# A change to a kernel

A Trainium2 kernel in raw Bass. Each change is traced through the code before it is run; then its result is given, and at the end why.

## The inputs

From the reference program:

~~~python
D_MODEL = 1024
BATCH = 1
SEQ = 256
DEPTH = 2
N_BRANCH = 4
HEAD_DIM = 64
BRANCH_WIDTH = D_MODEL // N_BRANCH
N_HEADS = BRANCH_WIDTH // HEAD_DIM
NORM_EPS = 1e-6
RW_DECAY_LORA = 64
RW_AAA_LORA = 64
RW_GATE_LORA = 128
RW_DECAY_SCALE = 0.606531
RW_LN_EPS = 64e-5
SB_BLOCK = 128
RET_CHUNK = 128
RET_GN_EPS = 1e-5
ROPE_BASE = 10000.0
CONV_WIDTH = 31
CONV_LN_EPS = 1e-5
D_FF = 2816
N_EXPERTS = 8
TOP_K = 2
D_FF_EXPERT = 1408
MOE_BLOCK = 256
RW_IN = 3 * BRANCH_WIDTH + RW_DECAY_LORA + RW_AAA_LORA + RW_GATE_LORA
SB_IN = 3 * BRANCH_WIDTH
RET_IN = 4 * BRANCH_WIDTH
CONV_IN = 2 * BRANCH_WIDTH
N_IN = RW_IN + SB_IN + RET_IN + CONV_IN
MIX_SPLITS = [RW_IN, RW_IN + SB_IN, RW_IN + SB_IN + RET_IN]
RW_SPLITS = [BRANCH_WIDTH, 2 * BRANCH_WIDTH, 3 * BRANCH_WIDTH,
             3 * BRANCH_WIDTH + RW_DECAY_LORA, 3 * BRANCH_WIDTH + RW_DECAY_LORA + RW_AAA_LORA]
DEPTH_2 = 1
N_HEADS_2 = 8
N_KV_GROUPS = 2
GROUP_SIZE = N_HEADS_2 // N_KV_GROUPS
CMP_STRIDE = 16
def setup_inputs(seed=0):
    out = dict(first_inputs(seed))
    for name, value in second_inputs(seed + 1).items():
        if name != "x":
            out[name + "_2"] = value
    return out
def setup_inputs(seed=0):
    import zlib
    import numpy as np
    out = dict(_drawn_inputs(seed))
    spreads = {}
    factors = {'rw_w2': 3.013,
     'rw_k_k': 15.136,
     'rw_ln_b': 8.0,
     'sb_q_norm': 3.072,
     'sb_k_norm': 2.737,
     'conv_b': 7.087,
     'conv_ln_b': 8.0,
     'q_norm_gain_2': 8.0,
     'k_norm_gain_2': 8.0,
     'cmp_b1_2': 8.0,
     'lru_ba_2': 64.0,
     'lru_bx_2': 45.236,
     'rel_bias_2': 5.845}
    for name, (base, spread) in spreads.items():
        noise = np.random.default_rng([zlib.crc32(name.encode()), seed]).standard_normal(out[name].shape)
        drawn = base * np.exp(spread * noise) if base else spread * noise
        out[name] = __import__('jax').numpy.asarray(drawn.astype(out[name].dtype))
    for name, factor in factors.items():
        out[name] = (out[name] * factor).astype(out[name].dtype)
    return out
~~~

## The kernel

This version passes the check below. Parts that the changes do not touch are left out, as marked.

~~~python
import concourse.bass as bass
import numpy as np
from concourse import mybir
F32 = mybir.dt.float32
U32 = mybir.dt.uint32
I32 = mybir.dt.int32
F32R = mybir.dt.float32r
ALU = mybir.AluOpType
ACT = mybir.ActivationFunctionType
AX = mybir.AxisListType
P = 128
T = 256
TT2 = T // P
D = 1024
KD = D // P
LAYERS = 2
RING = 11
# ... lines 18 to 25 left out
TAPS = 31
# ... lines 27 to 35 left out
EXPERTS = 8
CAP = 96
GROUPS = 6
# ... lines 39 to 41 left out
SEC_AT = MOE_AT + EXPERTS * EXP_BLOCKS
# ... lines 43 to 46 left out
NC = T // 16 - 1
VEC = 2 * T - 1
PCOL = {}
# ... lines 50 to 54 left out
    PCOL[_name] = (_at, _at + _n)
    _at += _n
PN = _at
PMAIN = PCOL["lora"][0]
# ... lines 59 to 74 left out
EPS_COL = {"norm": 0, "sbq": 1, "rwln": 2, "gn": 3, "one": 4}
def constants():
    c = np.zeros((P, CN), np.float32)
    def put(name, a):
        s, e = CCOL[name]
        c[:a.shape[0], s:e] = a.reshape(a.shape[0], e - s)
# ... lines 81 to 94 left out
    put("cos", np.tile(np.cos(ang.astype(np.float64)), (4, 1)).astype(np.float32))
    put("sin", np.tile(np.sin(ang.astype(np.float64)), (4, 1)).astype(np.float32))
# ... lines 97 to 102 left out
    put("negones", -np.ones((P, P), np.float32))
    same = i[:, None] // CH == i[None, :] // CH
    before = (same & (i[:, None] < i[None, :])).astype(np.float32)
    upto = (same & (i[:, None] <= i[None, :])).astype(np.float32)
    put("grams", np.stack([-before, upto, before, upto], 1))
# ... lines 108 to 114 stand in the diff
PARAMS2_AT = 29120
class Plan:
    def __init__(self, nc, known):
        self.sem = {e: nc.alloc_semaphore(f"{e}_steps") for e in ("pe", "act", "dve", "pool", "sp")}
        self.count = dict.fromkeys(self.sem, 0)
# ... lines 120 to 122 left out
    def done(self, engine, name=None, by=1):
        self.count[engine] += by
        if name:
            assert (self.section, name) not in self.steps, name
            self.steps[self.section, name] = (engine, self.count[engine])
        return self.sem[engine], by
    def after(self, name, section=None):
        engine, n = self.known[section or self.section, name] if self.known is not None else ("pe", 1)
        return self.sem[engine], n
def program(nc, dram, known):
    plan = Plan(nc, known)
    after, done = plan.after, plan.done
    blk_in = [nc.alloc_semaphore(f"block_in_slot{s}") for s in range(RING)]
    blk_used = nc.alloc_semaphore("blocks_used")
    sb = lambda name, *dims: nc.alloc_sbuf_tensor(name, [P, int(np.prod(dims))], F32)[:, :]
# ... lines 138 to 145 left out
    wt = sb("expert_weights", 2, 8).rearrange("p (a e) -> p a e", a=2)
    parts = nc.alloc_sbuf_tensor("dense_parts", [P, 1], I32)[:, :]
    params = sb("mixer_params", LAYERS, PMAIN).rearrange("p (l n) -> p l n", l=LAYERS)
    router_gain = sb("router_times_gain", KD, EXPERTS).rearrange("p (k e) -> p k e", k=KD)
    token_rms = sb("token_rms_reciprocals", TT2)
    arena_at = -(-nc.sbuf_base // 32) * 32
    arena = sb("arena", 56152 - (RING + HIS) * D - CN - 3 * KD * T - LAYERS * PMAIN - KD * EXPERTS - TT2)
    banks = {n: nc.alloc_psum_tensor(f"bank_{n}", [P, 512], F32)[:, :] for n in ("P0", "P1", "Z0", "Z1", "O", "C", "Y", "X")}
    def col(src, table, name, i=0, n=None):
        s, e = table[name]
        return src[:, s + i:(s + i + n) if n else e]
    C = lambda name, i=0, n=None: col(cst, CCOL, name, i, n)
    eps = lambda name: C("eps", EPS_COL[name], 1)
    ident = C("ident")
    env = dict(nc=nc, plan=plan, after=after, done=done, blk_in=blk_in, blk_used=blk_used, ring=ring, cst=cst, x=x, params=params, router_gain=router_gain, token_rms=token_rms,
               ring_lo=ring_lo, w_hi=w_hi, h_hi=h_hi, h_lo=h_lo, wt=wt, parts=parts, arena=arena, arena_at=arena_at, banks=banks, C=C, eps=eps, ident=ident, dram=dram, col=col)
    loop_sems = {}
    def sem(name, section=None):
        name = f"{section or plan.section}_{name}"
        if name not in loop_sems:
            loop_sems[name] = nc.alloc_semaphore(name)
        return loop_sems[name]
    env.update(sem=sem)
    routing, experts = gathered_sections(env)
    run_sections(env, load=load_section(env), mix0=mix_section(env, 0), dense=dense_section(env),
                 mix1=mix_section(env, 1), routing=routing)
    n_parts = nc.values_load(parts[0:1, :], min_val=0, max_val=EXPERTS)
    with nc.If(n_parts > 0):
        run_sections(env, overflow=overflow_section(env))
        nc.all_engine_barrier()
    run_sections(env, moe=experts, second=second_section(env))
# ... lines 177 to 193 left out
    def cut(*dims):
        n = int(np.prod(dims))
        a = env["arena"][:, at[0]:at[0] + n]
        at[0] += n
        assert at[0] <= env["arena"].shape[1], at[0]
        if len(dims) == 2:
            a = a.rearrange("p (a b) -> p a b", a=dims[0])
        elif len(dims) == 3:
            a = a.rearrange("p (a b c) -> p a b c", a=dims[0], b=dims[1])
        elif len(dims) == 4:
            a = a.rearrange("p (a b c d) -> p a b c d", a=dims[0], b=dims[1], c=dims[2])
        elif len(dims) == 5:
            a = a.rearrange("p (a b c d e) -> p a b c d e", a=dims[0], b=dims[1], c=dims[2], d=dims[3])
        return a
    cut.at = at
    return cut
def rounded(env, cut, name, a, n):
    start = -(-cut.at[0] // 8) * 8
    cut.at[0] = start + a * n
    assert cut.at[0] <= env["arena"].shape[1]
    t = env["nc"].alloc_sbuf_tensor_at(name, [P, a * n], F32R, offset=env["arena_at"] + 4 * start)
    return t[:, :].rearrange("p (a n) -> p a n", a=a)
# ... lines 216 to 218 left out
    return pe.matmul(out, lo, x_hi, start=False, stop=stop, skip_group_check=True)
# ... lines 220 to 224 left out
class Blocks:
    def __init__(self, env, pe, first, slots=None):
        self.env, self.pe, self.first, self.n, self.unreleased, self.splits = env, pe, first, 0, 0, 0
# ... lines 228 to 233 left out
    def col(self):
        return self.next().rearrange("p (k n) -> p k n", k=KD)
    def split(self, k=KD):
        slot, part = (self.first + self.n) % RING, self.splits % len(self.slots)
        self.n += 1
        self.splits += 1
        self.pe.wait_ge(self.env["sem"]("blocks_lo_parts_written"), self.splits)
# ... lines 241 to 252 left out
    def two_tiles(self, bank, x_hi, x_lo, ready):
        weights = [self.split(), self.split()]
# ... lines 255 to 272 left out
    def __init__(self, env, a, first, blocks, section=None, slots=None, raw=0):
        self.raw = raw
        self.slots = slots or env["w_hi"]
        self.env, self.a, self.first, self.blocks, self.n = env, a, first, blocks, 0
        self.done = env["sem"]("blocks_hi_parts_written", section)
    def upto(self, count):
        env, a = self.env, self.a
        for i in range(self.n, min(count - self.raw, len(self.blocks))):
            n = self.first + self.blocks[i]
            slot = n % RING
            a.wait_ge(env["blk_in"][slot], (n // RING + 1) * 16)
            if i >= len(self.slots):
                a.wait_ge(env["blk_used"], self.first + self.blocks[i - len(self.slots)] + 1)
            elif self.first:
                a.wait_ge(env["blk_used"], self.first)
            a.activation(self.slots[i % len(self.slots)], env["ring"][:, slot, :], ACT.Copy)\
             .then_inc(self.done, 1)
            self.n = i + 1
class LoParts:
    def __init__(self, env, v, first, blocks, section=None, slots=None, raw=0):
        self.raw = raw
        self.slots = slots or env["w_hi"]
        self.env, self.v, self.first, self.blocks, self.n = env, v, first, blocks, 0
        self.hi_done = env["sem"]("blocks_hi_parts_written", section)
        self.done = env["sem"]("blocks_lo_parts_written", section)
    def upto(self, count):
        env, v = self.env, self.v
        for i in range(self.n, min(count - self.raw, len(self.blocks))):
            slot = (self.first + self.blocks[i]) % RING
            v.wait_ge(self.hi_done, i + 1)
            v.tensor_tensor(env["ring_lo"][:, slot, :], env["ring"][:, slot, :], self.slots[i % len(self.slots)].bitcast(F32),
                            ALU.subtract).then_inc(self.done, 1)
            self.n = i + 1
# ... lines 306 to 310 left out
    after, done, ident, C = env["after"], env["done"], env["ident"], env["C"]
    cut = carver(env)
    cut.at[0] = SPARE_AT
# ... lines 314 to 317 left out
        for half in range(2):
            sp.dma_start(xin[:, :, half * 512:(half + 1) * 512],
                         dram["x"].rearrange("o (a p) d -> p (o a) d", p=P)[:, :, half * 512:(half + 1) * 512])\
              .then_inc(env["sem"](f"x_half{half}_in"), 16)
        sp.dma_start(env["params"][:, 0, :], dram["params"][0][:, 0:PMAIN]).then_inc(env["sem"]("params_0_in"), 16)
        load_blocks(env, sp, 0, RING)
        sp.dma_start(env["cst"][:, early:CN], dram["consts"][:, early:CN]).then_inc(env["sem"]("late_constants_in"), 16)
        sp.dma_start(env["params"][:, 1, :], dram["params"][1][:, 0:PMAIN]).then_inc(env["sem"]("params_1_in"), 16)
    def tensor(pe):
        pe.wait_ge(env["sem"]("early_constants_in"), 16)
        for k in range(KD):
            if k % 4 == 0:
                pe.wait_ge(env["sem"](f"x_half{k // 4}_in"), 16)
# ... lines 331 to 341 left out
    return dict(sync=sync, tensor=tensor, vector=vector)
def mix_section(env, layer):
    nc, dram, x, banks, h_hi, h_lo = (env[n] for n in ("nc", "dram", "x", "banks", "h_hi", "h_lo"))
    after, done, C, eps, ident, col, plan = (env[n] for n in ("after", "done", "C", "eps", "ident", "col", "plan"))
    first = MIX1_AT if layer else 0
    P0, P1, Z0, Z1, BO, BC, BY, BX = (banks[n] for n in ("P0", "P1", "Z0", "Z1", "O", "C", "Y", "X"))
    pair = lambda b: b.rearrange("p (j t) -> p j t", j=2)
    quad = lambda b: b.rearrange("p (j t) -> p j t", j=4)
    cut = carver(env)
    prm = env["params"][:, layer]
    R = lambda name, i=0, n=1: col(prm, PCOL, name, i, n)
    merged = cut(KD, T)
    gates = cut(2, KD, T)
# ... lines 355 to 366 left out
    cut.at[0] = region_at
# ... lines 368 to 371 left out
    cut.at[0] = max(cut.at[0], region_end)
# ... lines 373 to 383 left out
    cut.at[0] = SPARE_AT
# ... lines 385 to 390 left out
    S = rflat[:, 0:256].rearrange("p (a j n) -> p a j n", a=2, j=2)
# ... lines 392 to 396 left out
    xg = gates[:, 0]
    sqx2 = gates[:, 0]
    if layer == 0:
        env.update(dense_squares=sqx2, dense_xg=gates[:, 1], dense_rms=az[:, 0:T])
# ... lines 401 to 404 left out
        sp.dma_start(lora, dram["params"][layer][:, PMAIN:PN]).then_inc(env["sem"]("lora_weights_in"), 16)
        load_blocks(env, sp, first if layer else RING, first + MIX_BLOCKS)
    def gpsimd(g):
        if layer:
            g.wait_ge(*after("h2_lo_3", "mix0"))
        g.memset(praw[:, :, 0:1], 0.0).then_inc(*done("pool", "praw_zeroed"))
        if layer == 0:
            g.memset(KR, 0.0).then_inc(*done("pool"))
        g.memset(BK, 0.0).then_inc(*done("pool"))
        g.memset(u[:, :, 0:PAD], 0.0).then_inc(*done("pool", "zeroed"))
        for i in range(1, len(CONV)):
            j = CONV[i][0]
            g.wait_ge(*after(f"scaled_{i}"))
            if CONV[i] == (0, DVE_TAPS):
                g.wait_ge(*after("first_taps"))
            if i > 1:
                g.wait_ge(*after(f"tap_{i - 1}"))
            g.tensor_tensor(acc[:, j, :], acc[:, j, :], scaled[:, i % SCALED, :], ALU.add).then_inc(*done("pool", f"tap_{i}"))
    def tensor(pe):
        blocks = Blocks(env, pe, first)
        def project(bank, j, name=None):
# ... lines 426 to 478 left out
        pe.wait_ge(env["sem"]("lora_weights_in"), 16)
# ... lines 480 to 490 left out
            pe.wait_ge(env["sem"]("late_constants_in", "load"), 16)
# ... lines 492 to 776 left out
        def link(ins, name=None):
            ins.then_inc(*done("act", name))
            a.wait_ge(plan.sem["act"], plan.count["act"])
# ... lines 780 to 783 left out
            a.wait_ge(env["sem"]("early_constants_in", "load"), 16)
# ... lines 785 to 789 left out
                a.wait_ge(env["sem"](f"params_{layer}_in", "load"), 16)
# ... lines 791 to 834 left out
        act(eP, cumL, ACT.Exp, scale=-RW_SCALE)
        act(eN, cumL, ACT.Exp, scale=RW_SCALE)
# ... lines 837 to 977 left out
    def vector(v):
        def link(ins, name=None):
            ins.then_inc(*done("dve", name))
            v.wait_ge(plan.sem["dve"], plan.count["dve"])
        tt = lambda out, a0, a1, op, name=None: link(v.tensor_tensor(out, a0, a1, op), name)
        ts = lambda out, a0, s1, s2, op0, op1=None, name=None: link(
            v.tensor_scalar(out, a0, s1, s2, op0) if op1 is None else v.tensor_scalar(out, a0, s1, s2, op0, op1), name)
        stt = lambda out, a0, s, a1, op0, op1, name=None: link(
            v.scalar_tensor_tensor(out=out, in0=a0, scalar=s, in1=a1, op0=op0, op1=op1), name)
        MUL, ADD, SUB, MAX = ALU.mult, ALU.add, ALU.subtract, ALU.max
        lo = LoParts(env, v, first, MIX_SPLIT, raw=RAW)
# ... lines 989 to 992 left out
        def normed(gain, name, between=None):
# ... lines 994 to 1005 left out
        v.wait_ge(env["sem"](f"params_{layer}_in", "load"), 16)
# ... lines 1007 to 1036 left out
            v.wait_ge(env["sem"]("late_constants_in", "load"), 16)
# ... lines 1038 to 1080 left out
        def sb_norm(name, i):
            rms, raw = (sbqn, sbq) if name == "sbq" else (sbkn, sbk)
# ... lines 1083 to 1090 left out
        for raw, out, bank, swap, name in ((rq, rqr, BO, "swap_q", "rot_q"), (rkk, rkr, BC, "swap_k", "rot_k")):
# ... lines 1092 to 1281 left out
    return dict(sync=sync, gpsimd=gpsimd, tensor=tensor, scalar=scalar, vector=vector)
# ... lines 1283 to 1291 left out
def gathered_sections(env):
    x, wt, parts, banks, rg, rt = (env[n] for n in ("x", "wt", "parts", "banks", "router_gain", "token_rms"))
    after, done, C, eps, ident, col, plan = (env[n] for n in ("after", "done", "C", "eps", "ident", "col", "plan"))
    P0, P1, Z0, Z1, BO, BC, BY, BX = (banks[n] for n in ("P0", "P1", "Z0", "Z1", "O", "C", "Y", "X"))
    QUAD = 4
    wide = lambda g: 256 if g < GROUPS - 1 else 128
    group_banks = (P0, P1)
    x_banks = (BO, BC, Z0, Z1)
    gain = lambda k: col(env["params"][:, 1], PCOL, "norm_ffn", k, 1)
# ... lines 1301 to 1311 stand in the diff
    hE = [rounded(env, cut, f"gathered_{part}", EXPERTS * KD, CAP).rearrange("p (e k) s -> p e k s", k=KD)
          for part in ("hi", "lo")]
    sl, hid = cut(2, 256), cut(2, 256)
    hid_hi, hid_lo = (rounded(env, cut, f"expert_hidden_{part}", 4, CAP).rearrange("p (g i) s -> p g i s", g=2)
                      for part in ("hi", "lo"))
    y_hi, y_lo = (rounded(env, cut, f"expert_output_{part}", 1, D)[:, 0, :] for part in ("hi", "lo"))
# ... lines 1318 to 1324 stand in the diff
    slots = env["w_hi"] + [htm[i][:, a, :] for i in range(2) for a in range(TT2)]
    tm_bank = lambda a, half: (BO, BC, BY, BX)[2 * a + half]
    env["tm_bank"] = tm_bank
    gather_banks = (Z0, Z1, BO, BY, P0, P1, BC, BX)
    BLOCK_LEAD = 3
    def routing_sync(sp):
        sp.wait_ge(*after("x_3", "dense"))
        sp.wait_ge(*after("sbk_n", "mix1"))
        sp.dma_start(prm2, env["dram"]["params2"]).then_inc(env["sem"]("params2_in"), 16)
        load_blocks(env, sp, MOE_AT, MOE_AT + RING)
# ... lines 1335 to 1342 stand in the diff
        def logits(q):
            for k in (2 * q, 2 * q + 1):
                for a in range(TT2):
                    mm = pe.matmul(Z1[:, a * 8:(a + 1) * 8], x[:, k, a * P:(a + 1) * P], rg[:, k, :], start=(k + a == 0),
                                   stop=(k == KD - 1), skip_group_check=True)
# ... lines 1348 to 1357 left out
        pe.wait_ge(*after("router_gain", "mix1"))
        for q in range(4):
            pe.wait_ge(*after(f"x_{q}", "mix1"))
            logits(q)
# ... lines 1362 to 1386 stand in the diff
            v.wait_ge(plan.sem["dve"], plan.count["dve"])
        tt = lambda out, a0, a1, op, name=None: link(v.tensor_tensor(out, a0, a1, op), name)
        ts = lambda out, a0, s1, s2, op0, op1=None, name=None: link(
            v.tensor_scalar(out, a0, s1, s2, op0) if op1 is None else v.tensor_scalar(out, a0, s1, s2, op0, op1), name)
        stt = lambda out, a0, s, a1, op0, op1, name=None: link(
            v.scalar_tensor_tensor(out=out, in0=a0, scalar=s, in1=a1, op0=op0, op1=op1), name)
        MUL, ADD, SUB, MAX = ALU.mult, ALU.add, ALU.subtract, ALU.max
# ... lines 1394 to 1398 left out
        of_expert = lambda a: a.unsqueeze(2).broadcast_to([P, 2, 8])
        for logits, m, iu, oh in ((lg, m1, i1u, oh1), (lg2, m2, i2u, oh2)):
            second = oh is oh2
            if second:
                stt(lg2, oh1, NEG, lg, MUL, ADD)
            for a in range(TT2):
                link(v.max(m[:, a, :], logits[:, a, :]))
            for a in range(TT2):
                link(v.max_index(iu[:, a, :], m[:, a, :], logits[:, a, :]))
# ... lines 1408 to 1426 stand in the diff
        sp.wait_ge(*after("vec_end", "routing"))
        sp.dma_start(env["dram"]["bias_vec"].rearrange("(i h) n -> h i n", i=2), vec[0:8, :, 0:512])\
          .then_inc(env["sem"]("vec_stored", "routing"), 16)
    def tensor(pe):
# ... lines 1431 to 1441 stand in the diff
            mm.then_inc(*done("pe", f"p_hE_{n}"))
        blocks = Blocks(env, pe, MOE_AT, slots)
        def group(e, g, first, last):
            bank, rows = group_banks[g % 2], 8 // group_blocks(g)
# ... lines 1446 to 1456 left out
        def turned(e, g):
            pe.wait_ge(*after(f"hid_{e}_{g}"))
# ... lines 1459 to 1485 left out
        def backs():
            pe.wait_ge(*after("hE_lo_14"))
            for q in range(4):
                for i in range(4):
                    mm = pe.transpose(x_banks[q][0:CAP, i * P:(i + 1) * P], sel[:, 2 * q + i // 2, i % 2, :].bitcast(F32), ident)
                mm.then_inc(*done("pe", f"p_back_{q}"))
        def weights():
            pe.wait_ge(*after("hE_lo_15"))
# ... lines 1494 to 1508 stand in the diff
                    pe.wait_ge(*after("back_3"))
# ... lines 1510 to 1513 left out
            if e == 0:
                pe.wait_ge(*after("slot_weight"))
# ... lines 1516 to 1529 left out
        pe.wait_ge(env["sem"]("params2_in", "routing"), 16)
        for i in range(2):
            pe.wait_ge(*after(f"hidT_lo_{EXPERTS - 1}_{4 + i}"))
# ... lines 1533 to 1537 left out
        scatter(EXPERTS - 1)
    EVENTS = [(3, "silu", 0), (5, "turn", 0), (7, "silu", 1), (11, "turn", 1), (13, "silu", 2), (17, "turn", 2), (19, "silu", 3),
# ... lines 1540 to 1564 stand in the diff
                    a.wait_ge(*after(f"p_hidT_{e}_{g}"))
                    a.activation(hid_hi[:, g % 2, 0:n_i, :],
                                 group_banks[g % 2][:, 0:n_i * CAP].rearrange("p (i s) -> p i s", i=n_i), ACT.Copy)\
                     .then_inc(*done("act", f"hidT_hi_{e}_{g}"))
            hi.upto((e + 1) * EXP_BLOCKS + BLOCK_LEAD)
# ... lines 1570 to 1576 stand in the diff
        env["second_hi_parts"] = HiParts(env, a, SEC_AT, SEC_SPLIT, "second", raw=RAW)
    def vector(v):
        def link(ins, name=None):
            ins.then_inc(*done("dve", name))
            v.wait_ge(plan.sem["dve"], plan.count["dve"])
        tt = lambda out, a0, a1, op, name=None: link(v.tensor_tensor(out, a0, a1, op), name)
        ts = lambda out, a0, s1, s2, op0, op1=None, name=None: link(
            v.tensor_scalar(out, a0, s1, s2, op0) if op1 is None else v.tensor_scalar(out, a0, s1, s2, op0, op1), name)
        stt = lambda out, a0, s, a1, op0, op1, name=None: link(
# ... lines 1586 to 1626 stand in the diff
                        v.tensor_copy(back[0:CAP, 2 * q:2 * q + 2, :].rearrange("p e t -> p (e t)"), x_banks[q][0:CAP, :])\
# ... lines 1628 to 1635 stand in the diff
                    v.tensor_tensor(hid_lo[:, g % 2, 0:n_i, :],
                                    group_banks[g % 2][:, 0:n_i * CAP].rearrange("p (i s) -> p i s", i=n_i),
                                    hid_hi[:, g % 2, 0:n_i, :].bitcast(F32), SUB).then_inc(*done("dve", f"hidT_lo_{e}_{g}"))
            lo.upto((e + 1) * EXP_BLOCKS + BLOCK_LEAD)
# ... lines 1640 to 1646 stand in the diff
            v.wait_ge(*after(f"spread_{q}"))
            xs = x[:, 2 * q:2 * q + 2, :]
            v.tensor_tensor(xs, xs, x_banks[q].rearrange("p (j t) -> p j t", j=2), ADD).then_inc(*done("dve", f"x_{q}"))
    return (dict(sync=routing_sync, gpsimd=routing_gpsimd, tensor=routing_tensor, scalar=routing_scalar, vector=routing_vector),
            dict(sync=sync, tensor=tensor, scalar=scalar, vector=vector))
def dense_section(env):
    x, banks, h_hi, h_lo = (env[n] for n in ("x", "banks", "h_hi", "h_lo"))
    after, done, ident, plan = (env[n] for n in ("after", "done", "ident", "plan"))
    hid_banks = [banks[n] for n in ("Z0", "P1", "P0")]
    squares, xg, rms = (env[n] for n in ("dense_squares", "dense_xg", "dense_rms"))
    out_banks = [banks[n] for n in ("O", "C", "Y", "X")]
    tiles = DENSE_PARTS * FF_TILES
    cut = carver(env)
    cut.at[0] = SPARE_AT
    sl, hids = cut(3, T), cut(2, T)
# ... lines 1662 to 1664 left out
    def tensor(pe):
# ... lines 1666 to 1675 left out
        def up(f):
# ... lines 1677 to 1681 left out
            if f >= 3:
                pe.wait_ge(*after(f"hid_{f - 3}"))
# ... lines 1684 to 1718 left out
    def scalar(a):
        hi = env["dense_hi_parts"]
        hi.upto(RAW + 2)
        for f in range(tiles):
            hi.upto(3 * f + 2)
            if f < 2:
                a.wait_ge(*after(f"scaled_{f}"))
                a.activation(sl[:, f, :], sl[:, f, :], ACT.Silu).then_inc(*done("act", f"silu_{f}"))
            else:
                a.wait_ge(*after(f"tile_{f}"))
                a.activation(sl[:, f % 3, :], hid_banks[f % 3][:, 0:T], ACT.Silu).then_inc(*done("act", f"silu_{f}"))
            hi.upto(3 * f + 4)
    def vector(v):
        lo = env["dense_lo_parts"]
        lo.upto(RAW + 2)
        for f in range(2):
            v.wait_ge(*after(f"tile_{f}"))
            v.tensor_tensor(sl[:, f, :], hid_banks[f][:, 0:T], rms, ALU.mult).then_inc(*done("dve", f"scaled_{f}"))
        for f in range(tiles):
            lo.upto(3 * f + 2)
            hid = hids[:, f % 2, :]
            v.wait_ge(*after(f"silu_{f}"))
            v.tensor_tensor(hid, sl[:, f % 3, :], hid_banks[f % 3][:, T:2 * T], ALU.mult).then_inc(*done("dve", f"hid_{f}"))
            v.wait_ge(plan.sem["dve"], plan.count["dve"])
            if f < 2:
                v.tensor_tensor(hid, hid, rms, ALU.mult).then_inc(*done("dve"))
# ... lines 1745 to 1747 left out
            v.tensor_copy(hid_hi[:, f % 3, :], hid).then_inc(*done("dve"))
# ... lines 1749 to 1756 left out
    return dict(sync=sync, tensor=tensor, scalar=scalar, vector=vector)
def overflow_section(env):
    nc, x, wt, banks, ident, rt = (env[n] for n in ("nc", "x", "wt", "banks", "ident", "token_rms"))
    SLOTS = 3
    sem = lambda name: env["sem"](name, "overflow")
    out_banks = [banks[n] for n in ("O", "C", "Y", "X")]
    up_banks, Z0, Z1 = (banks["P0"], banks["P1"]), banks["Z0"], banks["Z1"]
    block_in = [sem(f"block_in_slot{s}") for s in range(SLOTS)]
    used, groups_in, gated, hid_done = sem("blocks_used"), sem("groups_in_psum"), sem("groups_silu"), sem("groups_multiplied")
    turned, turned_copied, zeroed = sem("groups_turned"), sem("groups_turned_and_copied"), sem("outputs_zeroed")
# ... lines 1767 to 1772 stand in the diff
    cut = carver(env)
    h = cut(KD, T)
    cut.at[0] = env["overflow_at"]
    w = cut(SLOTS, D)
    sl, hid = cut(TT2, 256), cut(TT2, 256)
    hidT = cut(FF_TILES + 1, T)
    we = cut(TT2)
    def sync(sp):
        with sp.Fori(0, EXPERTS) as e:
            for n in range(EXP_BLOCKS):
                block = sp.snap(nc.s_assert_within(e * EXP_BLOCKS + (MOE_AT + n), 0, BLOCKS - 1,
# ... lines 1784 to 1792 stand in the diff
            n = 0
# ... lines 1794 to 1825 left out
        for k in range(KD):
            for t in range(TT2):
# ... lines 1828 to 1836 stand in the diff
                for t in range(TT2):
# ... lines 1838 to 1844 stand in the diff
        v.reciprocal(g12[:, 0, :], g12[:, 0, :]).then_inc(weight_steps, 1)
        v.wait_ge(weight_steps, 2)
        v.tensor_tensor(g12[:, 1, :], g12[:, 0, :], dm_exp, ALU.mult).then_inc(weight_steps, 1)
        v.tensor_tensor(wt, oh1, of_expert(g12[:, 0, :]), ALU.mult).then_inc(weight_steps, 1)
        v.wait_ge(weight_steps, 4)
        v.tensor_tensor(over, oh2, of_expert(g12[:, 1, :]), ALU.mult).then_inc(weight_steps, 1)
# ... lines 1851 to 1857 stand in the diff
        v.memset(hid, 0.0).then_inc(hid_done, 1)
        v.wait_ge(hid_done, 1)
        with v.Fori(0, EXPERTS) as e:
            v.tensor_tensor(we, wt[:, :, e], rt, ALU.mult).then_inc(weight_copied, 1)
# ... lines 1862 to 1871 left out
        v.wait_ge(used, SLOTS + EXPERTS * EXP_BLOCKS)
        for q in range(4):
            v.tensor_copy(h[:, 2 * q:2 * q + 2, :], out_banks[q].rearrange("p (j t) -> p j t", j=2)).then_inc(copied, 1)
        v.wait_ge(copied, 4)
        v.wait_ge(turned_again, 1)
# ... lines 1877 to 1883 stand in the diff
    P0, P1, Z0, Z1, BO, BC, BY, BX = (banks[n] for n in ("P0", "P1", "Z0", "Z1", "O", "C", "Y", "X"))
    pair = lambda b: b.rearrange("p (j t) -> p j t", j=2)
    cut = carver(env)
    cut.at[0] = PARAMS2_AT
    prm = cut(QN)
    cut.at[0] = 0
    R = lambda name, i=0, n=1: col(prm, QCOL, name, i, n)
# ... lines 1891 to 1898 left out
    hid = cut(2, 2, 2, NC)
# ... lines 1900 to 1902 left out
    cut.at[0] = -(-cut.at[0] // 8) * 8
# ... lines 1904 to 1928 left out
    xg = bass.AP(uc.tensor, uc.offset, [uc.ap[0], [T, KD], [1, T]])
# ... lines 1930 to 1933 left out
    cut.at[0] = tabs_at
    tabs_lo = rounded(env, cut, "bias_tables_lo", 8, 384)
    ysb = tabs.rearrange("p h n -> p (h n)")[:, 0:TT2 * D].rearrange("p (a n) -> p a n", a=TT2)
    first = SEC_AT
    vec_dram = dram["bias_vec"]
    def sync(sp):
        sp.wait_ge(env["sem"]("vec_stored", "routing"), 16)
        sp.wait_ge(*after("x_3", "moe"))
# ... lines 1942 to 1953 left out
    def gpsimd(g):
        g.wait_ge(*after("x_3", "moe"))
        g.memset(kcd, 0.0).then_inc(*done("pool"))
        g.memset(up[:, :, 0:3], 0.0).then_inc(*done("pool", "zeroed"))
        g.wait_ge(*after("lru_i1"))
        g.wait_ge(*after("uc1"))
        for j in range(4):
            g.tensor_tensor(iu[:, j, :], iu[:, j, :], uc[:, j, :], ALU.mult).then_inc(*done("pool"))
        g.wait_ge(*after("lru_th"))
        for j in range(4):
            g.tensor_scalar(lrec[:, j, :], ru[:, j, :], -1.0, 1.0, ALU.mult, ALU.add).then_inc(*done("pool", "lru_rest" if j == 3 else None))
# ... lines 1965 to 1980 left out
        def tile(bank, j, waits=None):
            if blocks.n < RAW:
                return blocks.unsplit(bank[:, j * T:(j + 1) * T], xg, None if blocks.n else square_sum)
            hi, lo = blocks.split()
            for k in range(KD):
                if waits and k % 2 == 0:
                    pe.wait_ge(*after(f"{waits}_{k // 2}"))
                mm = three_passes(pe, bank[:, j * T:(j + 1) * T], hi[:, k, :], lo[:, k, :], h_hi[:, k, :], h_lo[:, k, :],
                                  k == 0, k == KD - 1)
                if k == 0:
                    blocks.release(mm)
            blocks.unreleased += 1
            return mm
# ... lines 1994 to 2209 left out
        def link(ins, name=None):
            ins.then_inc(*done("act", name))
            a.wait_ge(plan.sem["act"], plan.count["act"])
# ... lines 2213 to 2291 left out
        for n, out, bias, lru_banks in (("r", ru, "ba", (Z0, Z1)), ("i", iu, "bx", (BC, BO))):
# ... lines 2293 to 2339 left out
    def vector(v):
        def link(ins, name=None):
            ins.then_inc(*done("dve", name))
            v.wait_ge(plan.sem["dve"], plan.count["dve"])
# ... lines 2344 to 2348 left out
        MUL, ADD, SUB, MAX = ALU.mult, ALU.add, ALU.subtract, ALU.max
# ... lines 2350 to 2594 left out
        def put(name, a):
            s, e = PCOL[name]
            prm[l][:, s:e] = a
# ... lines 2598 to 2661 left out
~~~

## The check

Each version is built for the chip and then run in the instruction-level simulator with its race detector on. The run must end, and the outputs must be finite and agree with the reference within bounds. A version can fail by a data race, a semaphore race, a deadlock, NaN or inf, wrong values, a read of memory that it has not written, or a refusal by the build. The simulator fills memory that was never written with NaN and refuses most reads of bytes that still belong to an earlier tile.

## Change 1, to the kernel above

~~~diff
--- before.py
+++ after.py
@@ -108,7 +108,7 @@
     put("negstrict", -before.T)
     put("resets", np.tile((np.arange(T) % CH != 0).astype(np.float32), (P, 1)))
     put("eps", np.tile(np.array([NORM_EPS, NORM_EPS * HD, RW_LN_EPS, GN_EPS, 1.0, 0, 0, 0], np.float32), (P, 1)))
-    put("iota", np.tile(np.arange(CAP, dtype=np.float32), (P, 1)))
+    put("iota", np.tile(np.arange(1, CAP + 1, dtype=np.float32), (P, 1)))
     put("iota8", np.tile(np.arange(8, dtype=np.float32), (P, 1)))
     return c
 SPARE_AT = 28704
@@ -1301,11 +1301,15 @@
     cut = carver(env)
     xg = cut(KD, T)
     htm = [rounded(env, cut, f"tokens_{part}", TT2, D) for part in ("hi", "lo")]
-    lg, lg2, w8, m1, m2, i1, i2, oh1, oh2, chosen, rank, over = (cut(2, 8) for _ in range(12))
+    lg, lg2, m1, m2, i1, i2, oh1, oh2, rank, over = (cut(2, 8) for _ in range(10))
+    weight_and_rms = cut(2, EXPERTS, 2)
+    root, dm_scaled = cut(2), cut(2)
     i1u, i2u = i1.bitcast(U32), i2.bitcast(U32)
     idx, g12 = cut(2, 2), cut(2, 2)
     dm, dm_exp, most, ss = cut(2), cut(2), cut(2), cut(2, 2)
-    slot_weight = cut(EXPERTS)
+    slot_weight = cut(EXPERTS, 2)
+    chosen = rounded(env, cut, "chosen", TT2, EXPERTS)
+    strictT, ones = (rounded(env, cut, f"rounded_{n}", 1, P)[:, 0, :] for n in ("strictT", "ones"))
     sel = rounded(env, cut, "selection", EXPERTS * TT2, CAP).rearrange("p (e a) s -> p e a s", a=TT2)
     back = rounded(env, cut, "slots_to_tokens", EXPERTS, T)
     env["overflow_at"] = cut.at[0]
@@ -1318,7 +1322,7 @@
     vec = cut(2, 768)
     assert cut.at[0] <= PARAMS2_AT, cut.at[0]
     squares = sl.rearrange("p a n -> p (a n)")
-    env.update(gate_diff=dm, gate_exp=dm_exp, gates=g12, first=oh1, second=oh2, second_weights=over, rank=rank, tm_bank=None)
+    env.update(gate_raw=dm, token_root=root, gate_diff=dm_scaled, expanded_x=xg, gate_exp=dm_exp, gates=g12, first=oh1, second=oh2, second_weights=over, rank=rank, tm_bank=None)
     cut.at[0] = PARAMS2_AT
     prm2 = cut(QN)
     R2 = lambda name, i=0, n=1: col(prm2, QCOL, name, i, n)
@@ -1335,8 +1339,6 @@
         sp.wait_ge(*after("parts"))
     def routing_gpsimd(g):
         g.wait_ge(*after("x_3", "mix1"))
-        for k in range(KD):
-            g.tensor_scalar(xg[:, k, :], x[:, k, :], gain(k), None, ALU.mult).then_inc(*done("pool", f"xg_{k}"))
         g.memset(vec[0:8, :, VEC:VEC + 1], 0.0).then_inc(*done("pool", "vec_end"))
         g.wait_ge(*after("parts"))
     def routing_tensor(pe):
@@ -1362,25 +1364,34 @@
         for q in range(4):
             turn(q)
         pe.wait_ge(*after("chosen"))
-        pe.matmul(Z0[:, 0:8], C("strictT"), chosen[:, 0, :], start=True, stop=True)
-        pe.matmul(Z0[:, 8:16], C("ones"), chosen[:, 0, :], start=True, stop=False)
-        pe.matmul(Z0[:, 8:16], C("strictT"), chosen[:, 1, :], start=False, stop=True)
-        pe.matmul(Z0[:, 16:24], C("ones"), chosen[:, 0, :], start=True, stop=False)
-        pe.matmul(Z0[:, 16:24], C("ones"), chosen[:, 1, :], start=False, stop=True).then_inc(*done("pe", "ranks"))
+        pe.wait_ge(*after("rounded_ones"))
+        pe.matmul(Z0[:, 0:16], strictT, chosen.rearrange("p a e -> p (a e)"), start=True, stop=False, skip_group_check=True)
+        pe.matmul(Z0[:, 8:16], ones, chosen[:, 0, :], start=False, stop=False, skip_group_check=True)
+        pe.matmul(Z0[:, 16:24], ones, chosen[:, 0, :], start=False, stop=False, skip_group_check=True)
+        pe.matmul(Z0[:, 16:24], ones, chosen[:, 1, :], start=False, stop=True, skip_group_check=True).then_inc(*done("pe", "ranks"))
         pe.wait_ge(*after("parts"))
     def routing_scalar(a):
         env["expert_hi_parts"] = HiParts(env, a, MOE_AT, range(EXPERTS * EXP_BLOCKS), "moe", slots=slots)
         env["expert_hi_parts"].upto(len(env["w_hi"]))
+        a.wait_ge(*after("x_0", "mix1"))
+        a.activation(strictT, C("strictT"), ACT.Copy).then_inc(*done("act"))
+        a.activation(ones, C("ones"), ACT.Copy).then_inc(*done("act", "rounded_ones"))
         a.activation(dm_exp, eps("norm").broadcast_to([P, 2]), ACT.Sqrt).then_inc(*done("act"))
         for half in range(2):
             a.wait_ge(*after(f"p_xT_{half}"))
+            if half == 0:
+                a.activation(htm[0][:, 0, 0:512], tm_bank(0, 0), ACT.Copy).then_inc(*done("act", "htm_hi_0_0"))
             for t in range(TT2):
                 a.activation(squares, tm_bank(t, half), ACT.Square, accum_out=ss[:, half, t:t + 1])\
                  .then_inc(*done("act", f"squares_{half}_{t}"))
                 a.wait_ge(*after(f"squares_{half}_{t}"))
         a.wait_ge(*after("token_squares"))
-        a.activation(rt, ss[:, 0, :], ACT.Sqrt, scale=1.0 / D, bias=eps("norm")).then_inc(*done("act", "token_root"))
+        a.activation(root, ss[:, 0, :], ACT.Sqrt, scale=1.0 / D, bias=eps("norm")).then_inc(*done("act", "token_root"))
         a.wait_ge(*after("parts"))
+    def token_low_parts(v, tt, half, t):
+        c = slice(half * 512, (half + 1) * 512)
+        v.wait_ge(*after(f"htm_hi_{half}_{t}", "moe" if half + t else "routing"))
+        tt(htm[1][:, t, c], tm_bank(t, half), htm[0][:, t, c].bitcast(F32), ALU.subtract, f"htm_lo_{half}_{t}")
     def routing_vector(v):
         def link(ins, name=None):
             ins.then_inc(*done("dve", name))
@@ -1408,19 +1419,15 @@
             link(v.tensor_copy(idx[:, :, int(second)], iu[:, :, 0]))
             tt(oh, iota8, of_expert(idx[:, :, int(second)]), ALU.is_equal)
         tt(chosen, oh1, oh2, ADD, "chosen")
-        env["expert_lo_parts"].upto(2)
-        v.wait_ge(*after("squares_1_1"))
-        tt(ss[:, 0, :], ss[:, 0, :], ss[:, 1, :], ADD, "token_squares")
-        tt(dm, m2[:, :, 0], m1[:, :, 0], SUB)
+        token_low_parts(v, tt, 0, 0)
         v.wait_ge(*after("ranks"))
-        stt(rank, Z0[:, 0:16].rearrange("p (a e) -> p a e", a=2), 1.0, chosen, ADD, MUL)
-        ts(rank, rank, 1.0, None, SUB, name="rank")
         link(v.tensor_reduce(most[:, 0:1], Z0[:, 16:24], AX.X, MAX))
         ts(most[:, 1:2], most[:, 0:1], CAP + 0.5, float(EXPERTS), ALU.is_gt, MUL)
         link(v.tensor_copy(parts, most[:, 1:2]), "parts")
-        v.wait_ge(*after("token_root"))
-        link(v.reciprocal(rt, rt), "token_rms")
-        tt(dm, dm, rt, MUL, "gate_diff")
+        stt(rank, Z0[:, 0:16].rearrange("p (a e) -> p a e", a=2), 1.0, chosen.bitcast(F32), ADD, MUL, name="rank")
+        v.wait_ge(*after("squares_1_1"))
+        tt(ss[:, 0, :], ss[:, 0, :], ss[:, 1, :], ADD, "token_squares")
+        tt(dm, m2[:, :, 0], m1[:, :, 0], SUB, "gate_raw")
     def sync(sp):
         load_blocks(env, sp, MOE_AT + RING, SEC_AT + RING)
         sp.wait_ge(*after("vec"))
@@ -1431,11 +1438,15 @@
         pe.wait_ge(*after("rank", "routing"))
         for n in range(2 * KD):
             g, k = n // KD, n % KD
-            if n in (0, 4):
-                pe.wait_ge(*after(f"htm_lo_{n // 4}_1"))
+            if n == 0:
+                pe.wait_ge(*after("sel"))
             if n >= 8:
                 pe.wait_ge(*after(f"hE_lo_{n - 8}"))
+            if n in (2, 3):
+                pe.wait_ge(*after("htm_lo_0_1"))
             for part in range(2):
+                if n in (0, 4):
+                    pe.wait_ge(*after((f"htm_lo_{n // 4}_1" if part else f"htm_hi_{n // 4}_1")))
                 for a in range(TT2):
                     mm = pe.matmul(gather_banks[n % 8][:, 0:QUAD * CAP], htm[part][:, a, k * P:(k + 1) * P],
                                    sel[:, g * QUAD:(g + 1) * QUAD, a, :], start=(part + a == 0), stop=(part + a == 2))
@@ -1494,15 +1505,15 @@
             pe.wait_ge(*after("w8"))
             for e in range(EXPERTS):
                 for a in range(TT2):
-                    mm = pe.matmul(BX[0:CAP, e:e + 1], sel[:, e, a, :].bitcast(F32), w8[:, a, e:e + 1], start=(a == 0),
+                    mm = pe.matmul(BX[0:CAP, 2 * e:2 * e + 2], sel[:, e, a, :].bitcast(F32), weight_and_rms[:, a, e, :], start=(a == 0),
                                    stop=(a == 1))
             mm.then_inc(*done("pe", "p_slot_weight"))
         pe.wait_ge(*after("hE_lo_12"))
         for e in range(EXPERTS):
             group(e, 0, 0, 4)
             if e == 0:
+                weights()
                 backs()
-                weights()
                 pe.wait_ge(*after("hE_lo_13"))
             else:
                 if e == 1:
@@ -1540,25 +1551,28 @@
               (23, "turn", 3), (25, "silu", 4), (27, "silu", 5), (27, "turn", 4), (29, "turn", 5)]
     def scalar(a):
         hi = env["expert_hi_parts"]
-        a.wait_ge(*after("token_rms", "routing"))
-        for half in range(2):
-            for t in range(TT2):
-                a.activation(htm[0][:, t, half * 512:(half + 1) * 512], tm_bank(t, half), ACT.Identity, scale=rt[:, t:t + 1])\
-                 .then_inc(*done("act", f"htm_hi_{half}_{t}"))
+        a.activation(dm_exp, eps("norm").broadcast_to([P, 2]), ACT.Exp).then_inc(*done("act"))
+        for half, t in ((0, 1), (1, 0), (1, 1)):
+            a.activation(htm[0][:, t, half * 512:(half + 1) * 512], tm_bank(t, half), ACT.Copy)\
+             .then_inc(*done("act", f"htm_hi_{half}_{t}"))
         for n in range(2 * KD):
             g, k = n // KD, n % KD
+            if n == 6:
+                a.wait_ge(*after("gate_diff"))
+                a.activation(dm_exp, dm_scaled, ACT.Exp).then_inc(*done("act", "gate_exp"))
             a.wait_ge(*after(f"p_hE_{n}"))
             a.activation(hE[0][:, g * QUAD:(g + 1) * QUAD, k, :],
                          gather_banks[n % 8][:, 0:QUAD * CAP].rearrange("p (e s) -> p e s", e=QUAD), ACT.Identity, scale=gain(k))\
              .then_inc(*done("act", f"hE_hi_{n}"))
-        a.wait_ge(*after("gate_diff", "routing"))
-        a.activation(dm_exp, dm, ACT.Exp).then_inc(*done("act", "gate_exp"))
         for e in range(EXPERTS):
             for n, kind, g in EVENTS:
                 hi.upto(e * EXP_BLOCKS + n + 1 + BLOCK_LEAD)
                 if kind == "silu":
+                    if (e, g) == (0, 0):
+                        a.wait_ge(*after("slot_weight"))
                     a.wait_ge(*after(f"p_group_{e}_{g}"))
-                    a.activation(sl[0:CAP, g % 2, 0:wide(g)], group_banks[g % 2][0:CAP, 0:wide(g)], ACT.Silu)\
+                    a.activation(sl[0:CAP, g % 2, 0:wide(g)], group_banks[g % 2][0:CAP, 0:wide(g)], ACT.Silu,
+                                 scale=slot_weight[0:CAP, e, 1:2])\
                      .then_inc(*done("act", f"silu_{e}_{g}"))
                 else:
                     n_i = wide(g) // P
@@ -1570,7 +1584,7 @@
             a.wait_ge(*after(f"p_y_{e}"))
             for half, bank in enumerate((BY, BX)):
                 a.activation(y_hi[0:CAP, half * 512:(half + 1) * 512], bank[0:CAP, :], ACT.Identity,
-                             scale=slot_weight[0:CAP, e:e + 1]).then_inc(*done("act", f"y_hi_{e}_{half}"))
+                             scale=slot_weight[0:CAP, e, 0:1]).then_inc(*done("act", f"y_hi_{e}_{half}"))
         a.wait_ge(*after("p_vec"))
         for i in range(2):
             a.activation(vec[0:8, i, 0:VEC], group_banks[i][0:8, 0:VEC], ACT.Copy).then_inc(*done("act", "vec" if i else None))
@@ -1586,41 +1600,41 @@
             v.scalar_tensor_tensor(out=out, in0=a0, scalar=s, in1=a1, op0=op0, op1=op1), name)
         MUL, ADD, SUB, MAX = ALU.mult, ALU.add, ALU.subtract, ALU.max
         lo = env["expert_lo_parts"]
-        def low_parts(half):
-            for t in range(TT2):
-                v.wait_ge(*after(f"htm_hi_{half}_{t}"))
-                c = slice(half * 512, (half + 1) * 512)
-                stt(htm[1][:, t, c], tm_bank(t, half), rt[:, t:t + 1], htm[0][:, t, c].bitcast(F32), MUL, SUB, f"htm_lo_{half}_{t}")
         slot_numbers = C("iota").unsqueeze(1).broadcast_to([P, EXPERTS, CAP])
         for a in range(TT2):
             tt(sel[:, :, a, :], slot_numbers, rank[:, a, :].unsqueeze(2).broadcast_to([P, EXPERTS, CAP]), ALU.is_equal,
                "sel" if a else None)
-        low_parts(0)
-        low_parts(1)
+        for half, t in ((0, 1), (1, 0), (1, 1)):
+            token_low_parts(v, tt, half, t)
+        of_expert = lambda a: a.unsqueeze(2).broadcast_to([P, 2, 8])
+        v.wait_ge(*after("token_root", "routing"))
+        link(v.reciprocal(rt, root))
+        tt(dm_scaled, dm, rt, MUL, "gate_diff")
+        link(v.tensor_copy(weight_and_rms[:, :, :, 1], of_expert(rt)))
         for n in range(2 * KD):
             g, k = n // KD, n % KD
-            if n == 8:
-                lo.upto(3)
+            if n in (4, 12):
+                lo.upto(2 if n == 4 else 3)
+            if n == 9:
+                v.wait_ge(*after("gate_exp"))
+                ts(g12[:, 0, :], dm_exp, 1.0, None, ADD)
+                link(v.reciprocal(g12[:, 0, :], g12[:, 0, :]))
+                tt(g12[:, 1, :], g12[:, 0, :], dm_exp, MUL)
+                tt(weight_and_rms[:, :, :, 0], oh1, of_expert(g12[:, 0, :]), MUL)
+                tt(over, oh2, of_expert(g12[:, 1, :]), MUL)
+                tt(weight_and_rms[:, :, :, 0], weight_and_rms[:, :, :, 0], over, ADD, "w8")
             v.wait_ge(*after(f"hE_hi_{n}"))
             v.scalar_tensor_tensor(out=hE[1][:, g * QUAD:(g + 1) * QUAD, k, :],
                                    in0=gather_banks[n % 8][:, 0:QUAD * CAP].rearrange("p (e s) -> p e s", e=QUAD), scalar=gain(k),
                                    in1=hE[0][:, g * QUAD:(g + 1) * QUAD, k, :].bitcast(F32), op0=MUL, op1=SUB)\
              .then_inc(*done("dve", f"hE_lo_{n}"))
         lo.upto(3)
-        of_expert = lambda a: a.unsqueeze(2).broadcast_to([P, 2, 8])
-        v.wait_ge(*after("gate_exp"))
-        ts(g12[:, 0, :], dm_exp, 1.0, None, ADD)
-        link(v.reciprocal(g12[:, 0, :], g12[:, 0, :]))
-        tt(g12[:, 1, :], g12[:, 0, :], dm_exp, MUL)
-        tt(w8, oh1, of_expert(g12[:, 0, :]), MUL)
-        tt(over, oh2, of_expert(g12[:, 1, :]), MUL)
-        tt(w8, w8, over, ADD, "w8")
         for e in range(EXPERTS):
             for n, kind, g in EVENTS:
                 lo.upto(e * EXP_BLOCKS + n + BLOCK_LEAD)
-                if e == 0 and n == 5:
+                if e == 0 and n == 3:
                     v.wait_ge(*after("p_slot_weight"))
-                    link(v.tensor_copy(slot_weight[0:CAP, :], BX[0:CAP, 0:EXPERTS]), "slot_weight")
+                    link(v.tensor_copy(slot_weight[0:CAP].rearrange("p e i -> p (e i)"), BX[0:CAP, 0:2 * EXPERTS]), "slot_weight")
                 if e == 0 and n == 11:
                     for q in range(4):
                         v.wait_ge(*after(f"p_back_{q}"))
@@ -1628,8 +1642,9 @@
                          .then_inc(*done("dve", f"back_{q}"))
                 if kind == "silu":
                     v.wait_ge(*after(f"silu_{e}_{g}"))
-                    v.tensor_tensor(hid[0:CAP, g % 2, 0:wide(g)], sl[0:CAP, g % 2, 0:wide(g)],
-                                    group_banks[g % 2][0:CAP, wide(g):2 * wide(g)], MUL).then_inc(*done("dve", f"hid_{e}_{g}"))
+                    v.scalar_tensor_tensor(out=hid[0:CAP, g % 2, 0:wide(g)], in0=group_banks[g % 2][0:CAP, wide(g):2 * wide(g)],
+                                           scalar=slot_weight[0:CAP, e, 1:2], in1=sl[0:CAP, g % 2, 0:wide(g)], op0=MUL,
+                                           op1=MUL).then_inc(*done("dve", f"hid_{e}_{g}"))
                 else:
                     n_i = wide(g) // P
                     v.wait_ge(*after(f"hidT_hi_{e}_{g}"))
@@ -1640,7 +1655,7 @@
             for half, bank in enumerate((BY, BX)):
                 c = slice(half * 512, (half + 1) * 512)
                 v.wait_ge(*after(f"y_hi_{e}_{half}"))
-                v.scalar_tensor_tensor(out=y_lo[0:CAP, c], in0=bank[0:CAP, :], scalar=slot_weight[0:CAP, e:e + 1],
+                v.scalar_tensor_tensor(out=y_lo[0:CAP, c], in0=bank[0:CAP, :], scalar=slot_weight[0:CAP, e, 0:1],
                                        in1=y_hi[0:CAP, c].bitcast(F32), op0=MUL, op1=SUB).then_inc(*done("dve", f"y_lo_{e}_{half}"))
         env["second_lo_parts"] = LoParts(env, v, SEC_AT, SEC_SPLIT, "second", raw=RAW)
         for q in range(4):
@@ -1767,6 +1782,9 @@
     weight_copied = sem("expert_weight_copied")
     exponent, weight_steps, copied, turned_again = (sem(n) for n in ("gate_exponent", "token_weight_steps", "outputs_copied",
                                                                      "tokens_turned_again"))
+    root, raw, xg = (env[n] for n in ("token_root", "gate_raw", "expanded_x"))
+    gain = lambda k: env["col"](env["params"][:, 1], PCOL, "norm_ffn", k, 1)
+    x_scaled, scale_steps = sem("x_times_gain"), sem("token_scale_steps")
     dm, dm_exp, g12, oh1, oh2, over, rank, tm_bank = (env[n] for n in ("gate_diff", "gate_exp", "gates", "first", "second",
                                                                       "second_weights", "rank", "tm_bank"))
     wide = lambda g: 256 if g < GROUPS - 1 else 128
@@ -1784,9 +1802,12 @@
                                                    skip_runtime_bounds_check_because="the experts' blocks lie in the stream"))
                 sp.wait_ge(used, sp.snap(e * EXP_BLOCKS + (n + 1)))
                 sp.dma_start(w[:, n % SLOTS, :], env["dram"]["stream"][block]).then_inc(block_in[n % SLOTS], 16)
+    def gpsimd(g):
+        for k in range(KD):
+            g.tensor_scalar(xg[:, k, :], x[:, k, :], gain(k), None, ALU.mult).then_inc(x_scaled, 1)
     def tensor(pe):
         free = lambda count: pe.matmul(Z1[0:1, 0:1], ident[0:1, 0:1], ident[0:1, 0:1], start=True, stop=True).then_inc(used, count)
-        pe.wait_ge(*env["after"]("xg_7", "routing"))
+        pe.wait_ge(x_scaled, KD)
         pe.wait_ge(zeroed, 4)
         free(SLOTS)
         with pe.Fori(0, EXPERTS) as e:
@@ -1828,9 +1849,8 @@
                 mm = pe.transpose(tm_bank(t, k // 4)[:, (k % 4) * P:(k % 4 + 1) * P], x[:, k, t * P:(t + 1) * P], ident)
         mm.then_inc(turned_again, 1)
     def scalar(a):
-        a.wait_ge(*env["after"]("gate_diff", "routing"))
+        a.wait_ge(scale_steps, 2)
         a.activation(dm_exp, dm, ACT.Exp).then_inc(exponent, 1)
-        a.wait_ge(*env["after"]("token_rms", "routing"))
         with a.Fori(0, EXPERTS) as e:
             for g in range(GROUPS):
                 a.wait_ge(groups_in, a.snap(e * GROUPS + (g + 1)))
@@ -1838,7 +1858,10 @@
                     a.activation(sl[:, t, 0:wide(g)], up_banks[t][:, 0:wide(g)], ACT.Silu, scale=rt[:, t:t + 1]).then_inc(gated, 1)
     def vector(v):
         of_expert = lambda a: a.unsqueeze(2).broadcast_to([P, 2, 8])
-        v.wait_ge(*env["after"]("token_rms", "routing"))
+        v.wait_ge(*env["after"]("token_root", "routing"))
+        v.reciprocal(rt, root).then_inc(scale_steps, 1)
+        v.wait_ge(scale_steps, 1)
+        v.tensor_tensor(dm, raw, rt, ALU.mult).then_inc(scale_steps, 1)
         v.wait_ge(exponent, 1)
         v.tensor_scalar(g12[:, 0, :], dm_exp, 1.0, None, ALU.add).then_inc(weight_steps, 1)
         v.wait_ge(weight_steps, 1)
@@ -1851,7 +1874,7 @@
         v.wait_ge(weight_steps, 5)
         v.tensor_tensor(wt, wt, over, ALU.add).then_inc(weight_steps, 1)
         v.wait_ge(weight_steps, 6)
-        v.scalar_tensor_tensor(out=wt, in0=rank, scalar=CAP - 0.5, in1=wt, op0=ALU.is_gt, op1=ALU.mult).then_inc(weight_steps, 1)
+        v.scalar_tensor_tensor(out=wt, in0=rank, scalar=CAP + 0.5, in1=wt, op0=ALU.is_gt, op1=ALU.mult).then_inc(weight_steps, 1)
         v.wait_ge(weight_steps, 7)
         for b in out_banks:
             v.memset(b, 0.0).then_inc(zeroed, 1)
@@ -1877,7 +1900,7 @@
         for q in range(4):
             xs = x[:, 2 * q:2 * q + 2, :]
             v.tensor_tensor(xs, xs, h[:, 2 * q:2 * q + 2, :], ALU.add).then_inc(zeroed, 1)
-    return dict(sync=sync, tensor=tensor, scalar=scalar, vector=vector)
+    return dict(sync=sync, gpsimd=gpsimd, tensor=tensor, scalar=scalar, vector=vector)
 def second_section(env):
     nc, dram, x, banks, h_hi, h_lo = (env[n] for n in ("nc", "dram", "x", "banks", "h_hi", "h_lo"))
     after, done, C, eps, ident, col, plan = (env[n] for n in ("after", "done", "C", "eps", "ident", "col", "plan"))
~~~

### Trace

1. Hunks in order.
- `iota` becomes 1..96.
- Arena: `w8` goes; `weight_and_rms`, `root`, `dm_scaled`, a two-column `slot_weight`, and float32r `chosen`, `strictT`, `ones` arrive; `env` gains names.
- The GpSimd `xg` loop leaves routing.
- Four float32r rank matmuls into Z0, one `start=True`.
- `routing_scalar`: copies `strictT`, `ones`, `htm[0][:, 0, 0:512]`; Sqrt writes `root`.
- `token_low_parts` is new; `routing_vector` calls it for (0,0), reads Z0, writes `rank`, `ss`, `dm`.
- Gather waits change; the slot-weight matmul writes two BX columns per expert; `weights()` precedes `backs()`.
- Moe `scalar`: unscaled `htm` copies, an earlier Exp, Silu scaled by `slot_weight`.
- Moe `vector`: `rt`, `dm_scaled`, gate weights inside the gather loop; slot copy at n == 3; `hid` scaled.
- Overflow: own `xg` loop, semaphores `x_scaled`, `scale_steps`, threshold `CAP + 0.5`.

2. Ranks. A chosen token with c earlier tokens gets `rank` = c + 1, an unchosen one 0. Slot numbers 1..96 match chosen tokens only; overflow is rank 97 and up, which `CAP + 0.5` selects. The values agree.

3. Z0 bits. The first matmul clears the bank's bits and sets columns 0:16. The second adds onto 8:16; the third finds 16:24 clear and overwrites; the fourth adds. The Trainium skill, "PSUM — Partial Sum Buffer", gives this idiom for groups on disjoint columns; its warning about a second `first_mm` does not apply, since only one matmul has `start=True`. All operands are float32r, written by ScalarE (closed by `after("rounded_ones")`) and VectorE (closed by `after("chosen")`). The copies wait on `x_0` of mix1; what else occupies those arena bytes then is in omitted lines.

4. Bank `tm_bank(0, 0)`. `tm_bank = lambda a, half: (BO, BC, BY, BX)[2 * a + half]`, so (t=0, half=0) is BO, partitions 0 to 127, columns 0:512. ScalarE's stream in routing, by hand:
- wait `p_xT_0`;
- Copy reads BO, increments `htm_hi_0_0`;
- Square, t=0, reads BO, increments `squares_0_0`, then waits for it;
- Square, t=1, reads BY (`squares_0_1`);
- wait `p_xT_1`; Squares read BC (`squares_1_0`) and BX (`squares_1_1`).

VectorE's stream: `tt(chosen, ...)`, then `token_low_parts(v, tt, 0, 0)`, which holds `v.wait_ge(*after("htm_hi_0_0", "routing"))` and then `tt(htm[1][:, 0, c], tm_bank(0, 0), ...)`, a read of all of BO.

5. Is the VectorE read of BO ordered against the Square that reads BO? The wait is met at the ScalarE count of the Copy. The Square is the next ScalarE instruction, one count later, and has no wait in front of it. Its completion `squares_0_0` is waited on only by ScalarE itself in the printed lines. On VectorE, `v.wait_ge(*after("squares_1_1"))` stood directly after `lo_parts.upto(2)`; it now stands after the `rank` instruction, later than the BO read. The earlier VectorE work (max, max_index, is_equal) follows the logits in Z1, which TensorE issues before the `turn(q)` calls; none of the printed waits there names a Square. Lines 1394 to 1398 are left out and unchanged. In the other direction, ScalarE does not wait on `htm_lo_0_0` before its Square. So the Copy's increment releases VectorE onto BO at the point where ScalarE begins its Square on BO. Both are reads, but the same skill page states that two engines on one bank and quadrant collide, a ScalarE read against a VectorE read included, and that colliding readers mostly get wrong data. This pair is an unordered PSUM bank conflict. In the old code VectorE first read these banks in the moe section, behind `htm_hi`, which followed every Square.

6. The other three token banks in moe. ScalarE copies BY, BC, BX in turn after all Squares in its FIFO queue; VectorE reads BY after `htm_hi_0_1` while ScalarE is on BC, then BC while ScalarE is on BX. Each bank's ScalarE read is complete at the count VectorE waits for. These close.

7. Gathers. n=0 writes Z0 after `rank` and `sel`, both later than the two VectorE reads of Z0. Part 0 waits `htm_hi_0_1`, part 1 waits `htm_lo_0_1`, which on the linked VectorE stream follows `htm_lo_0_0`. n=2 (BO) and n=3 (BY) wait `htm_lo_0_1`. n=4 waits `htm_hi_1_1`, then `htm_lo_1_1`, so n=6 (BC) and n=7 (BX) come after the last reads of those banks. n=1 overwrites Z1, whose logits were consumed before `chosen`.

8. `dm_exp`. Routing has the warm-up Sqrt writing it with a semaphore increment. The new warm-up Exp opens moe `scalar` and writes it again; between the two stand the self-waits on `squares_*`, counts above the Sqrt's, which order them. The real Exp at n == 6 waits `gate_diff`, which follows VectorE's wait on `htm_hi_1_1`, a ScalarE count above the warm-up Exp. VectorE reads `dm_exp` after `gate_exp`. If overflow runs, `nc.all_engine_barrier()` separates it. Closed.

9. Cycles. ScalarE at n=6 needs `gate_diff`; VectorE produces it before its loop, needing `token_root` and three `htm_hi` counts, all earlier. VectorE at n=9 needs `gate_exp`, issued before `hE_hi_6`. TensorE n=8 needs `hE_lo_0`. `lo.upto(2)` at n=4 needs hi parts written in routing (the value of HIS is not printed). `weights()` waits `hE_lo_15` and `w8`; VectorE at event n=3 runs `lo.upto(6)` and waits `p_slot_weight`; ScalarE runs `hi.upto(7)` before waiting `slot_weight`. `slots` holds `w_hi` plus four `htm` halves, so whether hi part 6 needs a released block depends on HIS; group 0 is issued before `weights()` and releases its first three blocks without the Silu. No cycle shows in printed lines.

10. Slot weights. `weight_and_rms[..., 1]` is written before the loop, `[..., 0]` at n=9, both before `w8`. Each expert's group in BX starts and stops before the next `start=True`, columns 2e:2e+2 up to 16. BX's gather n=15 is read out by `hE_lo_15`. Silu takes `scale` = rms of the slot's token; `hid` multiplies the up half by it; empty slots get 0 from 0 times finite `rt`. The `scalar_tensor_tensor` has one PSUM tensor input, and all operands start at partition 0.

11. Overflow. `rt` and `dm` are written behind `scale_steps`; `raw` is written by the previous VectorE instruction stream through `link`. GpSimd touches SBUF only, and TensorE waits `x_scaled` = 8. Arena growth is about 330 words; the total against 29120 is not formed here.

12. Weighing. Values, accumulation bits, gather banks and waits close. One fault stands: step 5, where VectorE's subtract and ScalarE's Square both read BO with no semaphore between them, on every schedule, in routing, before anything in moe. Omitted lines could hide an order, and the arena assert is untested. The forecast is a PSUM bank conflict reported as a data race.

Verdict before the run: it fails with a data race (chance of passing: 27 in 100).

### Result

The version failed with a data race.

~~~text
PsumBankConflict: PSUM bank conflict (core 0): DVE READ(bank_O) and the earlier Activation READ(bank_O) both use PSUM bank 4, partitions 0-31, and nothing orders them: the earlier instruction is Activation instruction #540 and engine DVE is only synchronized with Activation instructions through #539.
Prior Instruction I-8353 : ACT Activation out=[dt.float32@arena_set+22520:[[31556, 128], [1, 512]], dt.float32@arena_set+6354:[[31556, 128], [1, 1]]] in=[dt.float32@bank_O_set:[[512, 128], [1, 512]], 0, 1, 0] func=ActivationFunctionType.Square  update:S[act_steps]++1
Current Instruction I-10305 : DVE TensorTensor wait:S[act_steps]>=350 out=[dt.float32r@tokens_lo_51_set:[[2048, 128], [1, 512]]] in=[dt.float32@bank_O_set:[[512, 128], [1, 512]], dt.float32@tokens_hi_50_set:[[2048, 128], [1, 512]]] op=AluOpType.subtract  update:S[dve_steps]++1
~~~

## Trying a fix

Step 5 found it: `bank_O` is BO, Activation #540 is `squares_0_0`, and #539 is likely the Copy. The TensorTensor's wait, `act_steps` >= 350, is `htm_hi_0_0`, one count short. Waiting on `squares_0_0` covers both reads; only the routing call needs it.

~~~diff
--- before.py
+++ after.py
@@ -1391,5 +1391,5 @@
     def token_low_parts(v, tt, half, t):
         c = slice(half * 512, (half + 1) * 512)
-        v.wait_ge(*after(f"htm_hi_{half}_{t}", "moe" if half + t else "routing"))
+        v.wait_ge(*(after(f"htm_hi_{half}_{t}", "moe") if half + t else after("squares_0_0", "routing")))
         tt(htm[1][:, t, c], tm_bank(t, half), htm[0][:, t, c].bitcast(F32), ALU.subtract, f"htm_lo_{half}_{t}")
     def routing_vector(v):
~~~

VectorE now starts on BO only once the Square has completed; ScalarE's next read is in BY. `squares_0_0` depends on `p_xT_0` and earlier ScalarE work, not on the low part, so no cycle forms. The moe calls keep their waits. The risk is a second fault hidden behind the first, in the reordered slot weights or aliased arena bytes; the printed waits there close. Chance of passing: 77 in 100.

The patched version passed the check.

The run confirms the one changed wait: the check passed (the patched version was not run on a chip). The patch cures the fault, because VectorE's read of BO now follows ScalarE's last routing read of it. It gives up only the chance for the subtract to start before that Square ends; the change is otherwise kept. The printed moe calls for (0,1), (1,0) and (1,1) need no mending, since they follow all four Squares.

## Why change 1 failed

The rule is in the Trainium skill, "PSUM — Partial Sum Buffer": two engines on one bank and quadrant at once collide, reads against reads included. Before the change, VectorE's low-part read of that bank stood in the moe section, behind a scaled ScalarE Identity activation issued after all four Squares. A chip would be harmed too when the reads overlap (not run): that page reports status 1004 and mostly wrong data for colliding readers.

The trace in hindsight. Steps 4 and 5 decided it and hold. One figure is false: step 11 puts the arena growth at about 330 words, but the printed cuts move `sel` by 280 words, alignment included; the verdict did not rest on it. Step 10 calls the Silu's scale the rms of the slot's token, but `rt` holds the reciprocal of that rms; the verdict did not rest on this either.

Step 5 rested on left-out lines of `routing_vector`; the message settles that they hold no wait covering the Square. Step 3 (earlier occupants of the arena bytes) and step 9 (HIS, block release) also rested on unprinted lines, and step 11 left the arena assert open. The version built, so the assert holds, and the patched version, which differs in one wait, passed, which closes the other two in the simulator. Whether the overflow branch of step 11 ran is not shown.

To carry over. When a change moves one engine's access to a PSUM bank, list every access that another engine makes to the same bank and quadrant, and check that each of them is ordered before or after the moved one. A wait that names only the instruction that produces the needed data can leave a later access unordered; a read against a read collides too.
